# A change to a kernel

A Trainium2 kernel in raw Bass. Each change is traced through the code before it is run; then its result is given, and at the end why.

## The inputs

From the reference program:

~~~python
D_MODEL = 1024
BATCH = 1
SEQ = 512
DEPTH = 1
HEAD_DIM = 64
DIFF_HEADS = 4
DIFF_VDIM = 2 * HEAD_DIM
DIFF_WIDTH = DIFF_HEADS * DIFF_VDIM
DIL_HEADS = 4
DIL_WIDTH = DIL_HEADS * HEAD_DIM
DIL_WINDOWS = (128, 512, 2048)
DIL_DILATIONS = (1, 4, 16)
DIL_NKEYS = DIL_WINDOWS[0] // DIL_DILATIONS[0] + 1
MEM_HEADS = 4
MEM_WIDTH = MEM_HEADS * HEAD_DIM
N_MEM = 256
D_MIX = DIFF_WIDTH + DIL_WIDTH + MEM_WIDTH
C_DIFF_Q = 0
C_DIFF_K = C_DIFF_Q + DIFF_WIDTH
C_DIFF_V = C_DIFF_K + DIFF_WIDTH
C_DIL_Q = C_DIFF_V + DIFF_WIDTH
C_DIL_K = C_DIL_Q + DIL_WIDTH
C_DIL_V = C_DIL_K + DIL_WIDTH
C_MEM_Q = C_DIL_V + DIL_WIDTH
D_IN = C_MEM_Q + MEM_WIDTH
Q_BLOCK = 128
DIL_Q_BLOCK = 64
N_EXPERTS = 32
TOP_K = 4
D_FF = D_MODEL
SWIGLU_ALPHA = 1.702
SWIGLU_LIMIT = 7.0
MOE_BLOCK = 256
NORM_EPS = 1e-5
kernel_name = "hymba_diff_dilated_mem_moe_block"
_drawn_inputs = setup_inputs
def setup_inputs(seed: int = 0) -> dict:
    key = jax.random.key(seed)
    ks = jax.random.split(key, 18)
    f32 = jnp.float32
    def nrm(k, shape, scale):
        return jax.random.normal(k, shape, f32) * scale
    return {
        "x": nrm(ks[0], (BATCH, SEQ, D_MODEL), 1.0),
        "mem": nrm(ks[1], (BATCH, N_MEM, D_MODEL), 1.0),
        "attn_norm_g": 1.0 + nrm(ks[2], (DEPTH, D_MODEL), 0.02),
        "mem_norm_g": 1.0 + nrm(ks[3], (DEPTH, D_MODEL), 0.02),
        "w_in": nrm(ks[4], (DEPTH, D_MODEL, D_IN), D_MODEL ** -0.5),
        "diff_lambda_qk": nrm(ks[5], (DEPTH, 4, HEAD_DIM), 0.1),
        "diff_subln_g": 1.0 + nrm(ks[6], (DEPTH, DIFF_VDIM), 0.02),
        "w_mem_kv": nrm(ks[7], (DEPTH, D_MODEL, 2 * MEM_WIDTH), D_MODEL ** -0.5),
        "w_out": nrm(ks[8], (DEPTH, D_MIX, D_MODEL), D_MIX ** -0.5),
        "ffn_norm_g": 1.0 + nrm(ks[9], (DEPTH, D_MODEL), 0.02),
        "w_router": nrm(ks[10], (DEPTH, D_MODEL, N_EXPERTS), D_MODEL ** -0.5),
        "b_router": nrm(ks[11], (DEPTH, N_EXPERTS), 0.01),
        "w_gate_up": nrm(ks[12], (DEPTH, N_EXPERTS, D_MODEL, 2 * D_FF), D_MODEL ** -0.5),
        "b_gate_up": nrm(ks[13], (DEPTH, N_EXPERTS, 2 * D_FF), 0.01),
        "w_down": nrm(ks[14], (DEPTH, N_EXPERTS, D_FF, D_MODEL), D_FF ** -0.5),
        "b_down": nrm(ks[15], (DEPTH, N_EXPERTS, D_MODEL), 0.01),
        "final_norm_g": 1.0 + nrm(ks[16], (D_MODEL,), 0.02),
    }
def setup_inputs(seed=0):
    import zlib
    import numpy as np
    out = dict(_drawn_inputs(seed))
    spreads = {}
    factors = {'mem_norm_g': 6.366,
     'b_gate_up': 23.871,
     'b_down': 27.567,
     'final_norm_g': 8.171,
     'diff_lambda_qk': 3.029,
     'diff_subln_g': 6.07,
     'ffn_norm_g': 3.053,
     'b_router': 4.22}
    for name, (base, spread) in spreads.items():
        noise = np.random.default_rng([zlib.crc32(name.encode()), seed]).standard_normal(out[name].shape)
        drawn = base * np.exp(spread * noise) if base else spread * noise
        out[name] = __import__('jax').numpy.asarray(drawn.astype(out[name].dtype))
    for name, factor in factors.items():
        out[name] = (out[name] * factor).astype(out[name].dtype)
    return out
~~~

## The kernel

This version passes the check below. Parts that the changes do not touch are left out, as marked.

~~~python
import math
from contextlib import ExitStack
import numpy as np
import concourse.bass as bass
from concourse import mybir
F32 = mybir.dt.float32
F32R = mybir.dt.float32r
I32 = mybir.dt.int32
U32 = mybir.dt.uint32
ALU = mybir.AluOpType
ACT = mybir.ActivationFunctionType
AX_X = mybir.AxisListType.X
P = 128
D = 1024
KT = D // P
S = 512
NT = S // P
MEM = 256
DH = 64
HEADS = 4
DIL = ((128, 1), (512, 4), (2048, 16))
E = 32
TOPK = 4
FF = 1024
# ... lines 25 to 30 left out
UC = 512
HALF = KT // 2 * UC
# ... lines 33 to 36 left out
C_IDENT, C_TRI, C_ONES, C_IOTA = 0, P, 2 * P, 3 * P
# ... lines 38 to 41 left out
def position_tables():
    p = np.arange(P)[:, None]
    dist = p - (np.arange(S)[None, :] - (S - P))
    slopes = [2.0 ** (-8.0 * (i + 1) / 8) for i in range(8)]
    out = np.full((8, P, S), NEG, np.float32)
    for h in range(HEADS):
# ... lines 48 to 50 left out
        out[HEADS + h] = np.where(count > 0, term, NEG)
    return out.astype(np.float32)
def constants():
# ... lines 54 to 59 left out
    for t in range(NT):
        c[:, C_TOK + t] = t * P + p + 1
    c[:, C_IDLE] = S + p + 1
# ... lines 63 to 78 stand in the diff
    x_rows = x.rearrange("b (t p) d -> p (b t) d", p=P)
    mem_rows = mem.rearrange("b (t p) d -> p (b t) d", p=P)
    out_rows = out.rearrange("b (t p) d -> p (b t) d", p=P)
    h_dram = nc.dram_tensor("normed_rows", (S, D), F32).ap()
# ... lines 83 to 89 stand in the diff
    with ExitStack() as ctx:
        def sb(name, shape, dt):
            return ctx.enter_context(nc.sbuf_tensor(name, shape, dt))
        def sem(name):
            return ctx.enter_context(nc.semaphore(name))
        raw = sb("raw", [P, 6, HALF], F32)
        w_hi = sb("w_hi", [P, 4, HALF], F32R)
        w_lo = sb("w_lo", [P, 4, HALF], F32R)
        R = sb("turned", [P, 2 * KT * S], F32R)
        F = sb("arena", [P, 15360], F32)
        cst = sb("cst", [P, N_CONST], F32)
        gains = sb("gains", [P, 3 * KT + 1], F32)
        stat = sb("stat", [P, 8, 8], F32)
        nrm = sb("nrm", [P, 4, 16], F32)
        lamw = sb("lamw", [P, 8], F32)
        psum = [ctx.enter_context(nc.psum_tensor(f"bank{i}", [P, 512], F32)) for i in range(8)]
        ident = cst[:, C_IDENT:C_IDENT + P]
# ... lines 107 to 111 left out
        act_hi = R[:, 0:KT * S].rearrange("p (k s) -> p k s", k=KT)
        act_lo = R[:, KT * S:].rearrange("p (k s) -> p k s", k=KT)
        xr = F[:, 0:4096].rearrange("p (t d) -> p t d", t=NT)
        mr = F[:, 4096:6144].rearrange("p (t d) -> p t d", t=2)
        junk = F[:, 13312:14336]
        lam_in = F[:, 14336:14592].rearrange("p (a d) -> p a d", a=4)
        gain_rows = F[0:3 * KT + 1, 14592:14592 + P]
        qk = F[:, 0:7168].rearrange("p (i s) -> p i s", i=14)
        dil_v = F[:, 7168:8192].rearrange("p (t n) -> p t n", t=NT)
        mem_v = F[:, 8192:8704].rearrange("p (t n) -> p t n", t=2)
        mem_k = F[:, 8704:9216].rearrange("p (t n) -> p t n", t=2)
        pos = F[:, 9216:13312].rearrange("p (h u) -> p h u", h=8)
# ... lines 124 to 131 stand in the diff
        def small(n):
            at[0] += n
            assert at[0] <= 12288
            return F[:, at[0] - n:at[0]]
# ... lines 136 to 143 left out
        picked_slot = F[:, 9728:10240].rearrange("p (t k e) -> p t k e", t=NT, k=TOPK)
# ... lines 145 to 156 left out
        lane_hot = F[:, 12288:14336].rearrange("p (i s) -> p i s", i=NT * TOPK)
        blk_hot = F[:, 8192:10496].rearrange("p (i j b) -> p i j b", i=NT * TOPK, j=3)
        e_cmp = F[:, 8192:9728].rearrange("p (b e) -> p b e", b=MAX_BLOCKS)
        tabs = F[:, 14336:14336 + 8 * MAX_BLOCKS].rearrange("p (i b) -> p i b", i=8)
        tok_f, gate_t, exp_f, idle_f = (tabs[:, i, :] for i in range(4))
        sum_row_i = tabs[:, 4, :].bitcast(I32)
        tok_i = tabs[:, 5, :].bitcast(I32)
        exp_i = tabs[:, 6, :].bitcast(I32)
# ... lines 165 to 174 stand in the diff
        hx, lx = (R[:, i * D:(i + 1) * D].rearrange("p (k s) -> p k s", k=KT) for i in (0, 1))
        ha, la = (R[:, i * D:(i + 1) * D].rearrange("p (k s) -> p k s", k=KT) for i in (2, 3))
        bias = R[:, 4 * D:7 * D]
        pick = R[:, 7 * D:7 * D + P]
        pick_y = R[:, 7 * D + P:7 * D + 2 * P]
        gains_turned, gains_ready = sem("gains_turned"), sem("gains_ready")
        const_in, gains_in, mem_in, x_in, pos_in, lam_in_s = (
            sem(n) for n in ("const_in", "gains_in", "mem_in", "x_in", "pos_in", "lam_in_s"))
        raw_in = [sem(f"raw_in{i}") for i in range(6)]
        hi_ready, lo_ready, half_used = sem("hi_ready"), sem("lo_ready"), sem("half_used")
        dve_seq = sem("dve_seq")
        squares = sem("squares")
        normed = sem("normed")
        turn_in, turn_hi, turn_lo = sem("turn_in"), sem("turn_hi"), sem("turn_lo")
        proj_in, proj_out = sem("proj_in"), sem("proj_out")
# ... lines 190 to 197 stand in the diff
        ht_in, ht_out, lg_in, lg_out = sem("ht_in"), sem("ht_out"), sem("lg_in"), sem("lg_out")
        top_ready, gates_e = sem("top_ready"), sem("gates_e")
        gather_go, scatter_go = sem("gather_go"), sem("scatter_go")
        chosen_ready, rank_in, hot_ready, tab_in, tab_ready = (
            sem(n) for n in ("chosen_ready", "rank_in", "hot_ready", "tab_in", "tab_ready"))
        bias_in_s, bias_ready = sem("bias_in_s"), sem("bias_ready")
        idx_ready, h_in, y_sent, x1_sent = (sem(n) for n in ("idx_ready", "h_in", "y_sent", "x1_sent"))
        xtp_done, xhi_ready, xlo_ready = sem("xtp_done"), sem("xhi_ready"), sem("xlo_ready")
        atp_done, ahi_ready, alo_ready = sem("atp_done"), sem("ahi_ready"), sem("alo_ready")
        pick_ready, pick_y_ready, ybias_done = sem("pick_ready"), sem("pick_y_ready"), sem("ybias_done")
        gu_done, gu_free, gate_ready, sig_ready, prod_ready, act_ready = (
            sem(n) for n in ("gu_done", "gu_free", "gate_ready", "sig_ready", "prod_ready", "act_ready"))
        y_free = sem("y_free")
        gf_in, fin_in, fin_out = sem("gf_in"), [sem(f"fin_in{t}") for t in range(NT)], sem("fin_out")
        out_sent = sem("out_sent")
        tasks = attention_tasks()
        real = {t: i for i, t in enumerate(t for t in tasks if t and t[0] != "mix")}
        turned = {t: i for i, t in enumerate(t for t in tasks if t)}
        by_turn = list(turned)
# ... lines 217 to 224 stand in the diff
            return t is not None and t[0] != "mix"
        def n_keys(t):
            return MEM if t[0] == "mem" else P * (t[2] + 1)
# ... lines 228 to 251 stand in the diff
                eng.wait_ge(half_used, 2 * TILES[n][0] + 2)
            else:
                eng.wait_ge(proj_in, sum(not t[5] for t in TILES[:n + 1]))
# ... lines 255 to 260 left out
        def _(sp):
            sp.dma_start(mr, mem_rows).then_inc(mem_in, 16)
            sp.dma_start(cst[:, :], const).then_inc(const_in, 16)
            for i, g in enumerate((attn_norm_g, mem_norm_g, ffn_norm_g)):
                sp.dma_start(gain_rows[i * KT:(i + 1) * KT, :], g.rearrange("o (k p) -> (o k) p", p=P)).then_inc(gains_in, 16)
            sp.dma_start(gain_rows[3 * KT:, :], diff_subln_g).then_inc(gains_in, 16)
            def first_phase(half):
                u, k0 = half // 2, half % 2 * (KT // 2)
                sp.dma_start(raw[:, half % 4, :].rearrange("p (k n) -> p k n", k=KT // 2),
                             phase_a[u][:, k0:k0 + KT // 2, :]).then_inc(raw_in[half % 4], 16)
            first_phase(0)
            first_phase(1)
            sp.dma_start(xr, x_rows).then_inc(x_in, 16)
            for half in range(2, 2 * PHASE_A_UNITS):
                if half >= 4:
                    sp.wait_ge(lo_ready, half - 3)
# ... lines 277 to 284 stand in the diff
                        sp.wait_ge(lo_ready, 11 + 2 * m + h if b is None else b * 12 + (11 + 2 * m + h))
                    sp.dma_start(raw[:, raw_slot(m, h), :].rearrange("p (k n) -> p k n", k=KT // 2),
                                 gu_dram[bass.ds(e, 1), :, h * (KT // 2):(h + 1) * (KT // 2), c * UC:(c + 1) * UC]
                                 .rearrange("e p k n -> p (e k) n")).then_inc(raw_in[raw_slot(m, h)], 16)
            def down(e, c, m, b=None):
                for h in range(2):
                    sp.wait_ge(lo_ready, 11 + 2 * m + h if b is None else b * 12 + (11 + 2 * m + h))
                    k0 = c * (KT // 2) + h * (KT // 4)
                    sp.dma_start(raw[:, raw_slot(m, h), :].rearrange("p (k n) -> p k n", k=KT // 4),
                                 dn_dram[bass.ds(e, 1), :, k0:k0 + KT // 4, :]
                                 .rearrange("e p k n -> p (e k) n")).then_inc(raw_in[raw_slot(m, h)], 16)
            sp.wait_ge(lo_ready, 14)
            gate_up(0, 0, 0)
            sp.wait_ge(lo_ready, 16)
            gate_up(0, 1, 1)
            sp.wait_ge(mix_lo, 2 * NT)
# ... lines 301 to 307 stand in the diff
            gate_up(0, 3, 3)
            sp.wait_ge(tab_ready, 1)
            loops = sp.value_load(loops_i[0:1, :], min_val=E - 1, max_val=MAX_LOOPS)
            gate_up(sp.value_load(exp_i[0:1, 1:2], min_val=0, max_val=E - 1), 0, 4)
            down(0, 0, 5)
            with sp.Fori(1, loops) as b:
                before, e, after = (sp.value_load(exp_i[0:1, bass.ds(b + i, 1)], min_val=0, max_val=E - 1)
# ... lines 315 to 318 left out
                down(before, 1, 3, b)
                gate_up(after, 0, 4, b)
                down(e, 0, 5, b)
            before = sp.value_load(exp_i[0:1, bass.ds(loops - 1, 1)], min_val=0, max_val=E - 1)
            e = sp.value_load(exp_i[0:1, bass.ds(loops, 1)], min_val=0, max_val=E - 1)
            gate_up(e, 1, 0, loops)
            gate_up(e, 2, 1, loops)
            gate_up(e, 3, 2, loops)
            down(before, 1, 3, loops)
            down(e, 0, 4, loops)
# ... lines 329 to 338 stand in the diff
        def _(pool):
            pool.dma_start(lam_in, diff_lambda_qk.to_broadcast([P, 4, DH])).then_inc(lam_in_s, 16)
            pool.wait_ge(exp_done, NR)
            pool.dma_start(w_rt, w_router[0].rearrange("(k p) e -> p k e", p=P)).then_inc(router_in, 16)
            pool.dma_start(br_row, b_router).then_inc(router_in, 16)
            pool.wait_ge(normed, 6 + NT)
            pool.wait_ge(x1_sent, 16)
            pool.dma_start(sum_dram[S:ROWS, :], xn[:, 0, :]).then_inc(y_sent, 16)
            for i in range(2):
                pool.dma_start(F[i * E:(i + 1) * E, 0:2 * FF], b_gate_up[0]).then_inc(bias_in_s, 16)
# ... lines 349 to 354 stand in the diff
                n = n if isinstance(n, int) else pool.snap(n)
                pool.tensor_copy(idx_gather, tok_i[:, column]).then_inc(idx_ready, 1)
                pool.wait_ge(idx_ready, n)
                pool.sem_inc(gather_go, 1)
                pool.indirect_dma_start(h_row, None, h_dram,
# ... lines 360 to 364 left out
            def scatter(b, n_idx):
                copied, rows, sent = pool.snap(n_idx), pool.snap(b + 2), pool.snap(b * 16 + 16)
                pool.wait_ge(y_sent, sent)
                pool.tensor_copy(idx_scatter, sum_row_i[:, bass.ds(b, 1)]).then_inc(idx_ready, 1)
                pool.wait_ge(idx_ready, copied)
                pool.wait_ge(y_free, rows)
                pool.sem_inc(scatter_go, 1)
                pool.indirect_dma_start(sum_dram, bass.IndirectOffsetOnAxis(idx_scatter, 0),
                                        y_row, None, compute_op=ALU.add).then_inc(y_sent, 16)
# ... lines 374 to 379 left out
            pool.wait_ge(y_sent, loops * 16 + 32)
            pool.wait_ge(h_in, loops * 16 + 32)
        @block.scalar
        def _(a):
            def hi(half, slot, raw_ap, raw_sem, value):
                a.wait_ge(raw_sem, value)
                if not isinstance(half, int) or half >= 4:
                    a.wait_ge(half_used, half - 3)
                a.activation(w_hi[:, slot, :], raw_ap, ACT.Copy).then_inc(hi_ready, 1)
            def hi_a(half):
                hi(half, half % 4, raw[:, half % 4, :], raw_in[half % 4], 16 * (half // 4 + 1))
            def hi_m(m, h, b=None):
                half = 16 + 2 * m + h
# ... lines 393 to 395 left out
            def mean_square(src, col):
                a.activation(junk, src, ACT.Square, scale=1.0 / math.sqrt(D),
                             accum_out=nrm[:, 0, col:col + 1]).then_inc(squares, 1)
# ... lines 399 to 404 left out
            hi_a(1)
# ... lines 406 to 411 left out
            a.wait_ge(normed, 2)
            for t in range(NT):
                a.wait_ge(squares, 2 + t)
                mean_square(xr[:, t, :], t)
            a.wait_ge(lam_dots, 1)
            a.activation(lamw[:, 2:4], lamw[:, 0:2], ACT.Exp).then_inc(lam_exp, 1)
            hi_a(2)
            hi_a(3)
            def proj_evac(n, dst, width):
                wait_tile(a, n)
                a.activation(dst, psum[proj_bank(n)][:, 0:width], ACT.Copy).then_inc(proj_out, 1)
            for j in range(2):
                proj_evac(j, mem_k[:, j, :], MEM)
            for t in range(2):
                proj_evac(2 + t, mem_v[:, t, :], MEM)
            for k in range(KT):
# ... lines 428 to 441 stand in the diff
                    proj_evac(DONE[i], *dsts[DONE[i] - 4])
                if i in SPLIT:
                    hi_a(SPLIT[i])
                t = task(i - LAG_T)
                if t is not None:
                    ti = turned[t]
                    a.wait_ge(pt_in, ti + 1)
                    if t[0] == "mix":
                        src = psum[4 + ti % 2][:, :].rearrange("p (k s) -> p k s", k=4)
                        dst = act_hi[:, 4 * t[1]:4 * t[1] + 4, t[2] * P:(t[2] + 1) * P]
                        a.activation(dst, src, ACT.Copy,
                                     scale=g_mix if t[1] == 0 else 1.0).then_inc(pt_out, 1)
                    else:
                        r = real[t]
                        if r >= 2:
                            a.wait_ge(pv_done, r - 1)
                        n = n_keys(t)
                        a.activation(pt[:, r % 2, 0:n], psum[4 + ti % 2][:, 0:n], ACT.Copy).then_inc(pt_out, 1)
                t = task(i)
                if is_real(t):
                    r = real[t]
                    st = stat[:, r % 8, :]
                    n = n_keys(t)
                    a.wait_ge(max_done, r + 1)
                    if t[0] == "mem":
                        if r >= 2:
                            a.wait_ge(pt_in, turned_index(r - 2) + 1)
                        a.activation(probs[:, r % 2, 0, 0:n], psum[2 * (r % 2)][:, 0:n], ACT.Exp,
                                     bias=st[:, 2:3], scale=SCALE, accum_out=st[:, 4:5]).then_inc(exp_done, 1)
                    else:
                        branches = 2 if t[0] == "diff" else 1
                        for j in range(branches):
                            ins = a.activation(probs[:, r % 2, j, 0:n], probs[:, r % 2, j, 0:n], ACT.Exp,
                                               bias=st[:, 2 + j:3 + j], accum_out=st[:, 4 + j:5 + j])
                        ins.then_inc(exp_done, 1)
# ... lines 477 to 483 stand in the diff
                    a.wait_ge(ht_in, i + 1)
                    if t >= 2:
# ... lines 486 to 508 left out
            def y_out(used, column, sent):
                a.wait_ge(half_used, used)
                a.wait_ge(y_sent, sent)
# ... lines 512 to 580 left out
            turn_act(1, b * 2 + 2)
            hi_m(5, 1, b)
            y_out(b * 12 + (16 + 2 * 5 + 2), bass.ds(b, 1), b * 16 + 16)
# ... lines 584 to 590 stand in the diff
            def link(ins):
# ... lines 592 to 599 stand in the diff
                for _ in range(3):
                    link(v.scalar_tensor_tensor(out=t1, in0=y, scalar=-0.5, in1=y, op0=ALU.mult, op1=ALU.mult))
                    link(v.tensor_tensor(t2, t1, ms, ALU.mult))
                    link(v.scalar_tensor_tensor(out=y, in0=t2, scalar=1.5, in1=y, op0=ALU.add, op1=ALU.mult))
            def lo(half, slot, raw_ap):
                v.wait_ge(hi_ready, half + 1)
                v.tensor_tensor(w_lo[:, slot, :], raw_ap, w_hi[:, slot, :].bitcast(F32),
                                ALU.subtract).then_inc(lo_ready, 1)
            def lo_a(half):
                lo(half, half % 4, raw[:, half % 4, :])
            def lo_m(m, h, b=None):
                half = 16 + 2 * m + h
                lo(half if b is None else b * 12 + half, half % 4, raw[:, raw_slot(m, h), :])
            v.wait_ge(gains_turned, 1)
            link(v.tensor_copy(gains[:, :], psum[0][:, 0:3 * KT + 1]))
            v.tensor_scalar(g_mix, g_mix, 1.0 - LAM_INIT, None, ALU.mult).then_inc(gains_ready, 1)
            v.wait_ge(gains_ready, 1)
            v.wait_ge(squares, 2)
            rsqrt(2)
            for t in range(2):
                v.tensor_scalar(mr[:, t, :], mr[:, t, :], nrm[:, 1, t:t + 1], None, ALU.mult).then_inc(normed, 1)
            lo_a(0)
            lo_a(1)
            for k in range(KT):
                v.wait_ge(turn_hi, k + 1)
                v.scalar_tensor_tensor(out=act_lo[:, k, 0:MEM], in0=psum[k][:, 0:MEM], scalar=g_mem[:, k:k + 1],
                                       in1=act_hi[:, k, 0:MEM].bitcast(F32), op0=ALU.mult,
                                       op1=ALU.subtract).then_inc(turn_lo, 1)
            v.wait_ge(lam_in_s, 16)
            for j in range(2):
                link(v.tensor_tensor_reduce(lam_in[:, 2 * j, :], lam_in[:, 2 * j, :], lam_in[:, 2 * j + 1, :],
                                            1.0, 0.0, ALU.mult, ALU.add, lamw[:, j:j + 1]))
            v.tensor_copy(lamw[:, 6:8], lamw[:, 0:2]).then_inc(lam_dots, 1)
            v.wait_ge(squares, 2 + NT)
            rsqrt(NT)
            for t in range(NT):
                v.tensor_scalar(xr[:, t, :], xr[:, t, :], nrm[:, 1, t:t + 1], None, ALU.mult).then_inc(normed, 1)
# ... lines 637 to 640 left out
            link(v.tensor_scalar(lamw[:, 5:6], lamw[:, 4:5], LAM_INIT, None, ALU.subtract))
            for k in range(KT):
                v.wait_ge(turn_hi, KT + k + 1)
# ... lines 644 to 650 stand in the diff
                r = real[t]
                st = stat[:, r % 8, :]
                n = n_keys(t)
                v.wait_ge(sc_ready, r + 1)
                if t[0] == "mem":
                    link(v.tensor_reduce(st[:, 0:1], psum[2 * (r % 2)][:, 0:n], AX_X, ALU.max))
                    v.tensor_scalar(st[:, 2:3], st[:, 0:1], -SCALE, None, ALU.mult).then_inc(max_done, 1)
                    return
                if r >= 2:
                    v.wait_ge(pt_in, turned_index(r - 2) + 1)
                branches = 2 if t[0] == "diff" else 1
                table = t[1] if t[0] == "diff" else HEADS + t[1]
                for j in range(branches):
                    link(v.tensor_tensor_reduce(probs[:, r % 2, j, 0:n], psum[2 * (r % 2) + j][:, 0:n],
                                                pos[:, table, S - n:S], SCALE, NEG, ALU.add, ALU.max,
                                                st[:, j:j + 1]))
                v.tensor_scalar(st[:, 2:2 + branches], st[:, 0:branches], -1.0, None,
                                ALU.mult).then_inc(max_done, 1)
            def combine(t):
                r = real[t]
                st = stat[:, r % 8, :]
                n = n_keys(t)
                v.wait_ge(exp_done, r + 1)
                if t[0] != "diff":
# ... lines 675 to 677 left out
                link(v.tensor_scalar(st[:, 7:8], st[:, 7:8], lamw[:, 5:6], None, ALU.mult))
                p1, p2 = probs[:, r % 2, 0, 0:n], probs[:, r % 2, 1, 0:n]
                link(v.tensor_scalar(p1, p1, st[:, 6:7], None, ALU.mult))
                v.scalar_tensor_tensor(out=p1, in0=p2, scalar=st[:, 7:8], in1=p1, op0=ALU.mult,
                                       op1=ALU.add).then_inc(prob_ready, 1)
            mixes = [0]
            def finish(t):
                if t[0] == "mix":
                    ti = turned[t]
                    mixes[0] += 1
                    v.wait_ge(pt_out, ti + 1)
                    src = psum[4 + ti % 2][:, :].rearrange("p (k s) -> p k s", k=4)
                    part = (slice(None), slice(4 * t[1], 4 * t[1] + 4), slice(t[2] * P, (t[2] + 1) * P))
                    v.scalar_tensor_tensor(out=act_lo[part], in0=src, scalar=g_mix if t[1] == 0 else 1.0,
                                           in1=act_hi[part].bitcast(F32), op0=ALU.mult,
                                           op1=ALU.subtract).then_inc(mix_lo, 1)
                    return
                kind, h, qb = t
                r = real[t]
# ... lines 697 to 726 stand in the diff
                    add_residual(DONE[i])
                if is_real(task(i)):
                    soft(task(i))
                if is_real(task(i - 1)):
                    combine(task(i - 1))
                if task(i - LAG_V) is not None:
                    finish(task(i - LAG_V))
                if i in SPLIT:
                    lo_a(SPLIT[i])
            v.wait_ge(router_in, 32)
            v.tensor_tensor(w_rt, w_rt, g_ffn.unsqueeze(2).to_broadcast([P, KT, E]), ALU.mult).then_inc(router_g, 1)
# ... lines 738 to 744 stand in the diff
                link(v.max(top[:, t, :], lg[:, t, :]))
                link(v.max_index(top_i[:, t, :], top[:, t, :], lg[:, t, :]))
                if t < NT - 1:
                    lo_m(t // 2, t % 2)
            v.tensor_scalar(ntop, top[:, :, 0], -1.0, None, ALU.mult).then_inc(top_ready, 1)
            link(v.tensor_copy(top_f, top_i))
            link(v.tensor_tensor(picked, iota[:, 0:E].unsqueeze(1).unsqueeze(1).to_broadcast([P, NT, TOPK, E]),
                                 top_f[:, :, 0:TOPK].unsqueeze(3).to_broadcast([P, NT, TOPK, E]), ALU.is_equal))
            link(v.tensor_tensor(chosen, picked[:, :, 0, :], picked[:, :, 1, :], ALU.add))
            link(v.tensor_tensor(chosen, chosen, picked[:, :, 2, :], ALU.add))
            v.tensor_tensor(chosen, chosen, picked[:, :, 3, :], ALU.add).then_inc(chosen_ready, 1)
# ... lines 756 to 759 left out
            link(v.tensor_scalar(n_blk, count, float(P), 1.0, ALU.is_gt, ALU.add))
            for j in (2, 3):
                link(v.scalar_tensor_tensor(out=n_blk, in0=count, scalar=float(P * j), in1=n_blk,
                                            op0=ALU.is_gt, op1=ALU.add))
# ... lines 764 to 809 left out
            v.wait_ge(bias_in_s, 64)
# ... lines 811 to 839 left out
            def clamp(c, n):
# ... lines 841 to 846 left out
                v.scalar_tensor_tensor(out=prod_c[:, c % 2, :], in0=up_c[:, c % 2, :], scalar=1.0,
                                       in1=gate_c[:, c % 2, :], op0=ALU.add, op1=ALU.mult).then_inc(prod_ready, 1)
            def activate(c, n):
                v.wait_ge(sig_ready, n)
                v.wait_ge(prod_ready, n)
                v.tensor_tensor(act[:, c * 256:(c + 1) * 256], prod_c[:, c % 2, :], sig_c[:, c % 2, :],
                                ALU.mult).then_inc(act_ready, 1)
# ... lines 854 to 933 left out
            turn_act(1, b * 2 + 2)
            lo_m(5, 1, b)
            v.wait_ge(gf_in, 16)
# ... lines 937 to 943 stand in the diff
            def three(bank, a, b, first=False, last=False):
                pe.matmul(bank, a[0], b[0], start=first, stop=False)
                pe.matmul(bank, a[0], b[1], start=False, stop=False)
                return pe.matmul(bank, a[1], b[0], start=False, stop=last)
            def w_part(slot, c0, c1):
                return w_hi[:, slot, c0:c1], w_lo[:, slot, c0:c1]
            def project(n, part=None):
                u, width, turned_out, c0, s0, is_last = TILES[n]
                bank = psum[proj_bank(n)][:, 0:width]
                for k in range(KT) if part is None else range(part * (KT // 2), (part + 1) * (KT // 2)):
                    half = 2 * u + k // 4
                    at0 = k % 4 * UC + c0
                    if k % 4 == 0:
                        pe.wait_ge(lo_ready, half + 1)
                    if turned_out:
                        ins = three(bank, w_part(half % 4, at0, at0 + P),
                                    (act_hi[:, k, s0:s0 + width], act_lo[:, k, s0:s0 + width]), k == 0, k == KT - 1)
                    else:
                        ins = three(bank, (act_hi[:, k, s0:s0 + P], act_lo[:, k, s0:s0 + P]),
                                    w_part(half % 4, at0, at0 + width), k == 0, k == KT - 1)
                    if is_last and k == 3:
                        ins.then_inc(half_used, 1)
                if part != 0:
                    ins.then_inc(half_used if is_last else proj_in, 1)
            def fill(n, part):
                if part != 1:
                    if n < N_IN:
                        pe.wait_ge(proj_out, n)
                    else:
                        pe.wait_ge(mix_lo, NT + (n - N_IN) // 2 + 1)
                        if proj_bank(n) == 0:
                            pe.wait_ge(exp_done, NR)
                        elif n == N_IN:
                            pe.wait_ge(proj_out, n)
                        else:
                            pe.wait_ge(wo_done, n - N_IN)
# ... lines 980 to 982 left out
            pe.transpose(psum[0][:, 0:3 * KT + 1], gain_rows, ident[0:3 * KT + 1, 0:3 * KT + 1]).then_inc(gains_turned, 1)
            pe.wait_ge(gains_ready, 1)
            pe.wait_ge(normed, 2)
            for k in range(KT):
                for t in range(2):
                    ins = pe.transpose(psum[k][:, t * P:(t + 1) * P], mr[:, t, k * P:(k + 1) * P], ident)
# ... lines 989 to 992 left out
            pe.wait_ge(normed, 6)
            pe.wait_ge(proj_out, 4)
            for k in range(KT):
                for t in range(NT):
                    ins = pe.transpose(psum[k][:, t * P:(t + 1) * P], xr[:, t, k * P:(k + 1) * P], ident)
                ins.then_inc(turn_in, 1)
            pe.wait_ge(turn_lo, 2 * KT)
            for n in range(4, N_DENSE):
                if n >= 8:
                    pe.wait_ge(proj_out, n - 3)
                project(n)
            pe.wait_ge(proj_out, N_DENSE)
            for i in range(ALL_STEPS):
                t = task(i)
# ... lines 1007 to 1017 stand in the diff
                            rows = slice(j * DH, (j + 1) * DH)
                            ins = pe.matmul(psum[2 * (r % 2) + j][:, 0:n], qk[rows, h, q0:q0 + P],
                                            qk[rows, 4 + h, 0:n], start=True, stop=True)
                    else:
                        rows = slice(h % 2 * DH, (h % 2 + 1) * DH)
                        q_tile, keys = (8, qk[rows, 10 + h // 2, 0:n]) if kind == "dil" \
                            else (12, mem_k[rows, h // 2, :])
                        ins = pe.matmul(psum[2 * (r % 2)][:, 0:n], qk[rows, q_tile + h // 2, q0:q0 + P], keys,
# ... lines 1026 to 1029 left out
                t = task(i - LAG_T)
                if t is not None:
                    ti = turned[t]
# ... lines 1033 to 1047 stand in the diff
                        for kb in range(n_keys(t) // P):
                            ins = pe.transpose(psum[4 + ti % 2][:, kb * P:(kb + 1) * P],
                                               probs[:, r % 2, 0, kb * P:(kb + 1) * P], ident)
                    ins.then_inc(pt_in, 1)
                t = task(i - LAG_V)
                if is_real(t):
# ... lines 1054 to 1061 stand in the diff
                                  "dil": dil_v[:, kb, h * DH:(h + 1) * DH],
                                  "mem": mem_v[:, kb % 2, h * DH:(h + 1) * DH]}[kind]
                        ins = pe.matmul(psum[out_bank(r)][:, 0:P if kind == "diff" else DH],
                                        pt[:, r % 2, kb * P:(kb + 1) * P], values,
                                        start=kb == 0, stop=kb == nb - 1)
                    ins.then_inc(pv_done, 1)
            pe.wait_ge(exp_done, NR)
            pe.wait_ge(out_done, NR)
            pe.wait_ge(router_in, 32)
            pe.wait_ge(router_g, 1)
            for t in range(NT):
                pe.wait_ge(normed, 6 + t + 1)
                for q in range(2):
# ... lines 1075 to 1077 left out
                    for k in range(4):
                        ins = pe.transpose(psum[i % 4][:, k * P:(k + 1) * P],
                                           xn[:, t, (4 * q + k) * P:(4 * q + k + 1) * P], ident)
# ... lines 1081 to 1101 left out
            def half_in(m, h, b):
                half = 16 + 2 * m + h
                pe.wait_ge(lo_ready, half + 1 if b is None else b * 12 + (half + 1))
                return half % 4
            def gate_up(m, c, b, n_free, rows=None, n_pick=None, turns=None):
                pe.wait_ge(gu_free, n_free)
                for h in range(2):
                    slot = half_in(m, h, b)
                    if rows is not None:
                        pe.wait_ge(xlo_ready, rows[h])
# ... lines 1112 to 1128 left out
            def turn_acts(q, n):
                pe.wait_ge(act_ready, n)
                for k in range(4):
                    c0 = (4 * q + k) * P
# ... lines 1133 to 1141 left out
            def down(m, u, b, n_act, turn=None):
                pe.wait_ge(alo_ready, n_act)
                for h in range(2):
                    slot = half_in(m, h, b)
                    for kk in range(2):
                        k = 4 * u + 2 * h + kk
                        for c in range(2):
                            at0 = kk * D + c * 512
# ... lines 1150 to 1202 left out
~~~

## The check

Each version is built for the chip and then run in the instruction-level simulator with its race detector on. The run must end, and the outputs must be finite and agree with the reference within bounds. A version can fail by a data race, a semaphore race, a deadlock, NaN or inf, wrong values, a read of memory that it has not written, or a refusal by the build. The simulator fills memory that was never written with NaN and refuses most reads of bytes that still belong to an earlier tile.

## Change 1, to the kernel above

~~~diff
--- before.py
+++ after.py
@@ -63,16 +63,14 @@
     c[:, C_ROWMOD] = np.where(p < 2 * E, p % E, -1)
     return c
 def attention_tasks():
-    tasks = [("diff", h, qb) for qb in range(NT) for h in range(HEADS)]
-    late = []
-    for qb in range(NT):
-        heads = [(kind, h, qb) for kind in ("dil", "mem") for h in range(HEADS)]
-        if qb == 0:
-            tasks += heads[:2] + [("mix", 0, t) for t in range(NT)] + heads[2:]
-        else:
-            tasks += heads[:1] + late + heads[1:]
-        late = [("mix", 1, qb)]
-    return tasks + [None] + late
+    short = [[(kind, h, qb) for kind in ("dil", "mem") for h in range(HEADS)] for qb in range(NT)]
+    diff = [[("diff", h, qb) for h in range(HEADS)] for qb in range(NT)]
+    tasks = short[0] + short[1] + short[2]
+    tasks += short[3][:2] + [("mix", 1, 0)] + short[3][2:5] + [("mix", 1, 1)] + short[3][5:]
+    tasks += diff[0][:2] + [("mix", 1, 2)] + diff[0][2:] + diff[1][:2] + [("mix", 1, 3), ("mix", 0, 0)] + diff[1][2:]
+    for qb in (2, 3):
+        tasks += diff[qb][:2] + [("mix", 0, qb - 1)] + diff[qb][2:]
+    return tasks + [None, ("mix", 0, NT - 1)]
 def hymba_layer(nc, x, mem, attn_norm_g, mem_norm_g, w_in, diff_lambda_qk, diff_subln_g, w_mem_kv,
                 w_out, ffn_norm_g, w_router, b_router, w_gate_up, b_gate_up, w_down, b_down,
                 final_norm_g, const, postab, out):
@@ -83,7 +81,7 @@
     sum_dram = nc.dram_tensor("sum_rows", (ROWS, D), F32).ap()
     def weight_columns(w, c):
         return w.rearrange("(k p) n -> p k n", p=P)[:, :, c * UC:(c + 1) * UC]
-    phase_a = [weight_columns(w_mem_kv[0], 0)] + [weight_columns(w_in[0], c) for c in range(5)] \
+    phase_a = [weight_columns(w_mem_kv[0], 0)] + [weight_columns(w_in[0], c) for c in (3, 4, 0, 1, 2)] \
         + [weight_columns(w_out[0], c) for c in range(2)]
     gu_dram = w_gate_up[0].rearrange("e (k p) n -> e p k n", p=P)
     dn_dram = w_down[0].rearrange("e (k p) n -> e p k n", p=P)
@@ -124,8 +122,8 @@
         probs = F[:, 13312:15360].rearrange("p (i j s) -> p i j s", i=2, j=2)
         diff_v = raw[:, 4, :].rearrange("p (t n) -> p t n", t=NT)
         pt = raw[:, 5, 0:1024].rearrange("p (i s) -> p i s", i=2)
-        mix = raw[:, 5, 1024:2048].rearrange("p (i n) -> p i n", i=2)
-        xn = F[:, 4096:8192].rearrange("p (t d) -> p t d", t=NT)
+        xn = F[:, 0:4096].rearrange("p (t d) -> p t d", t=NT)
+        xr2 = F[:, 4096:8192].rearrange("p (t d) -> p t d", t=NT)
         hT = F[:, 8192:10240].rearrange("p (i k s) -> p i k s", i=2, k=KT)
         w_rt = F[:, 10240:10496].rearrange("p (k e) -> p k e", k=KT)
         at = [10496]
@@ -165,10 +163,10 @@
         loops_i = tabs[:, 7, 0:1].bitcast(I32)
         idx_gather = F[:, 15000:15001].bitcast(I32)
         idx_scatter = F[:, 15001:15002].bitcast(I32)
-        bias_in = F[0:2 * E, 0:3 * FF]
-        h_row = F[:, 4096:5120]
-        act = F[:, 5120:6144]
-        y_row = F[:, 6144:7168]
+        bias_in = F[0:2 * E, 4096:4096 + 3 * FF]
+        h_row = F[:, 0:1024]
+        act = F[:, 1024:2048]
+        y_row = F[:, 2048:3072]
         gate_c, up_c, prod_c, sig_c = (F[:, 7168 + 512 * i:7680 + 512 * i].rearrange("p (i n) -> p i n", i=2)
                                        for i in range(4))
         g_final = F[:, 9728:10752]
@@ -190,8 +188,8 @@
         lam_dots, lam_exp, lam_ready = sem("lam_dots"), sem("lam_exp"), sem("lam_ready")
         sc_ready, max_done, exp_done, prob_ready = (
             sem(n) for n in ("sc_ready", "max_done", "exp_done", "prob_ready"))
-        pt_in, pt_out, mix_lo, pv_done, out_done = (
-            sem(n) for n in ("pt_in", "pt_out", "mix_lo", "pv_done", "out_done"))
+        pt_in, pt_out, mix_lo, pv_done, out_done, rows_normed = (
+            sem(n) for n in ("pt_in", "pt_out", "mix_lo", "pv_done", "out_done", "rows_normed"))
         x_again, wo_done, x1_ready = sem("x_again"), sem("wo_done"), sem("x1_ready")
         rows_out = sem("rows_out")
         router_in, router_g = sem("router_in"), sem("router_g")
@@ -217,8 +215,12 @@
         NR, NTURN = len(real), len(turned)
         LAG_T, LAG_V = 2, 3
         STEPS = len(tasks) + LAG_V
+        N_SHORT = 2 * HEADS * NT
+        LAST_BANK1 = N_SHORT - 5
         def out_bank(r):
-            return 1 if r > HEADS * NT and r % 2 else 6
+            return 1 if r <= LAST_BANK1 and r % 2 else 6
+        def out_bank_before(r):
+            return max((q for q in range(r) if out_bank(q) == out_bank(r)), default=None)
         def task(i):
             return tasks[i] if 0 <= i < len(tasks) else None
         def is_real(t):
@@ -228,24 +230,30 @@
         def turned_index(r):
             return turned[list(real)[r]]
         TILES = [(0, MEM, True, 0, 0), (0, MEM, True, P, 0), (0, MEM, False, MEM, 0), (0, MEM, False, MEM, P)]
-        for u in (1, 2, 3, 4):
-            TILES += [(u, 512, False, 0, t * P) if u == 3 else (u, S, True, t * P, 0) for t in range(NT)]
-        TILES += [(5, 256, False, 0, t * P) for t in range(NT)] + [(5, S, True, 256 + j * P, 0) for j in range(2)]
+        TILES += [(1, S, True, j * P, 0) for j in range(4)]
+        N_DENSE = len(TILES)
+        TILES += [(2, 256, False, 0, 0)] + [(2, S, True, 256 + j * P, 0) for j in range(2)]
+        TILES += [(2, 256, False, 0, t * P) for t in range(1, NT)]
+        TILES += [(u, S, True, h * P, 0) for u in (3, 4) for h in range(HEADS)]
+        TILES += [(5, 512, False, 0, t * P) for t in range(NT)]
         N_IN = len(TILES)
-        N_DENSE = 16
+        DIL_V, MEM_Q, DIFF_K, DIFF_V = (8, 11, 12, 13), (9, 10), (18, 19, 20, 21), (22, 23, 24, 25)
         TILES += [(u, 512, False, 0, t * P) for t in range(NT) for u in (6, 7)]
         TILES = [t + (all(other[0] != t[0] for other in TILES[n + 1:]),) for n, t in enumerate(TILES)]
         def proj_bank(n):
             return n % 4 if n < N_DENSE else 0 if n == len(TILES) - 1 else 7
         FILL, at_step = {}, 0
+        V_STEPS = [24, 25, 27, 29, 32, 34, 37, 39]
         for n in range(N_DENSE, len(TILES)):
             if n >= N_IN:
-                at_step = max(at_step, tasks.index(("mix", 1, (n - N_IN) // 2)) + LAG_V + 1)
+                at_step = max(at_step, tasks.index(("mix", 0, (n - N_IN) // 2)) + LAG_V + 1)
             for part in ((None,) if TILES[n][1] == 256 else (0, 1)):
+                if n in DIFF_V:
+                    at_step = V_STEPS[2 * (n - DIFF_V[0]) + part]
                 FILL[at_step] = (n, part)
                 at_step += 1
         DONE = {i + 1: n for i, (n, part) in FILL.items() if part != 0}
-        SPLIT = {1: 10, 3: 11, 9: 12, 11: 13, 17: 14, 19: 15}
+        SPLIT = {1: 6, 3: 7, 9: 8, 11: 9, 17: 10, 19: 11, 26: 12, 28: 13, 41: 14, 43: 15}
         ALL_STEPS = max(STEPS, max(DONE) + 1)
         def wait_tile(eng, n):
             if TILES[n][5]:
@@ -277,8 +285,8 @@
                 first_phase(half)
                 if half == 3:
                     sp.dma_start(pos, postab.rearrange("h p u -> p h u")).then_inc(pos_in, 16)
-            sp.wait_ge(pt_in, turned[("mix", 0, NT - 1)] + 1)
-            sp.dma_start(xr, x_rows).then_inc(x_again, 16)
+            sp.wait_ge(pt_in, turned[("mix", 1, NT - 1)] + 1)
+            sp.dma_start(xr2, x_rows).then_inc(x_again, 16)
             def gate_up(e, c, m, b=None):
                 for h in range(2):
                     if b is not None or 2 * m + h >= 6:
@@ -301,7 +309,7 @@
             sp.wait_ge(pv_done, NR)
             gate_up(0, 2, 2)
             sp.wait_ge(wo_done, 2 * NT)
-            sp.dma_start(sum_dram[0:S, :].rearrange("(t p) d -> p t d", p=P), xr).then_inc(x1_sent, 16)
+            sp.dma_start(sum_dram[0:S, :].rearrange("(t p) d -> p t d", p=P), xr2).then_inc(x1_sent, 16)
             for t in range(NT):
                 sp.wait_ge(normed, 6 + t + 1)
                 sp.dma_start(h_dram[t * P:(t + 1) * P, :], xn[:, t, :]).then_inc(rows_out, 16)
@@ -329,10 +337,10 @@
             down(e, 1, 5, loops)
             sp.wait_ge(y_sent, loops * 16 + 32)
             for t in range(NT):
-                sp.dma_start(xr[:, t, :], sum_dram[t * P:(t + 1) * P, :]).then_inc(fin_in[t], 16)
+                sp.dma_start(xr2[:, t, :], sum_dram[t * P:(t + 1) * P, :]).then_inc(fin_in[t], 16)
             for t in range(NT):
                 sp.wait_ge(fin_out, t + 1)
-                sp.dma_start(out_rows[:, t, :], xr[:, t, :]).then_inc(out_sent, 16)
+                sp.dma_start(out_rows[:, t, :], xr2[:, t, :]).then_inc(out_sent, 16)
             sp.wait_ge(rows_out, 16 * NT)
             sp.wait_ge(out_sent, 16 * NT)
         @block.gpsimd
@@ -349,6 +357,7 @@
                 pool.dma_start(F[i * E:(i + 1) * E, 2 * FF:3 * FF], b_down[0]).then_inc(bias_in_s, 16)
             pool.wait_ge(tab_ready, 1)
             pool.wait_ge(rows_out, 16 * NT)
+            pool.wait_ge(y_sent, 16)
             pool.dma_start(g_final, final_norm_g.unsqueeze(0).to_broadcast([P, D])).then_inc(gf_in, 16)
             loops = pool.value_load(loops_i[0:1, :], min_val=E - 1, max_val=MAX_LOOPS)
             def gather(column, n):
@@ -428,14 +437,13 @@
                 a.wait_ge(turn_in, KT + k + 1)
                 a.activation(act_hi[:, k, :], psum[k][:, :], ACT.Copy,
                              scale=g_attn[:, k:k + 1]).then_inc(turn_hi, 1)
-            n = 4
-            dsts = [(qk[:, i, :], S) for i in range(8)] + [(diff_v[:, t, :], 512) for t in range(NT)]
-            dsts += [(qk[:, 8 + i, :], S) for i in range(4)]
-            dsts += [(dil_v[:, t, :], 256) for t in range(NT)] + [(qk[:, 12 + i, :], S) for i in range(2)]
+            dsts = [(qk[:, 8 + i, :], S) for i in range(4)]
+            dsts += [(dil_v[:, 0, :], 256)] + [(qk[:, 12 + i, :], S) for i in range(2)]
+            dsts += [(dil_v[:, t, :], 256) for t in range(1, NT)]
+            dsts += [(qk[:, i, :], S) for i in range(8)] + [(diff_v[:, t, :], 512) for t in range(NT)]
+            hi_a(4)
+            hi_a(5)
             for n in range(4, N_DENSE):
-                if n % 4 == 0:
-                    hi_a(n // 2 + 2)
-                    hi_a(n // 2 + 3)
                 proj_evac(n, *dsts[n - 4])
             for i in range(STEPS):
                 if DONE.get(i, N_IN) < N_IN:
@@ -477,7 +485,7 @@
             for t in range(NT):
                 a.wait_ge(wo_done, 2 * t + 2)
                 a.wait_ge(squares, 6 + t)
-                mean_square(xr[:, t, :], t)
+                mean_square(xr2[:, t, :], t)
             for t in range(NT):
                 for q in range(2):
                     i = 2 * t + q
@@ -584,7 +592,7 @@
             for t in range(NT):
                 a.wait_ge(fin_in[t], 16)
                 a.wait_ge(squares, 10 + t)
-                mean_square(xr[:, t, :], t)
+                mean_square(xr2[:, t, :], t)
         @block.vector
         def _(v):
             seq = [0]
@@ -592,8 +600,8 @@
                 seq[0] += 1
                 ins.then_inc(dve_seq, 1)
                 v.wait_ge(dve_seq, seq[0])
-            def rsqrt(n):
-                ms, y, t1, t2 = (nrm[:, i, 0:n] for i in range(4))
+            def rsqrt(n, c0=0):
+                ms, y, t1, t2 = (nrm[:, i, c0:c0 + n] for i in range(4))
                 link(v.tensor_scalar(ms, ms, EPS, None, ALU.add))
                 link(v.tensor_scalar(t1.bitcast(I32), ms.bitcast(I32), 1, None, ALU.arith_shift_right))
                 link(v.tensor_scalar(y.bitcast(I32), t1.bitcast(I32), -1, 0x5F3759DF, ALU.mult, ALU.add))
@@ -644,7 +652,7 @@
                 v.scalar_tensor_tensor(out=act_lo[:, k, :], in0=psum[k][:, :], scalar=g_attn[:, k:k + 1],
                                        in1=act_hi[:, k, :].bitcast(F32), op0=ALU.mult,
                                        op1=ALU.subtract).then_inc(turn_lo, 1)
-            for half in range(4, 10):
+            for half in range(4, 6):
                 lo_a(half)
             v.wait_ge(pos_in, 16)
             def soft(t):
@@ -697,30 +705,28 @@
                 o = psum[out_bank(r)]
                 v.wait_ge(pv_done, r + 1)
                 if kind != "diff":
-                    if qb >= 2 and (kind, h) == ("dil", 0):
-                        v.wait_ge(pt_in, turned[("mix", 1, qb - 2)] + 1)
-                    at0 = 256 * (kind == "mem") + h * DH
-                    v.tensor_scalar(mix[:, qb % 2, at0:at0 + DH], o[:, 0:DH], stat[:, r % 8, 6:7], None,
-                                    ALU.mult).then_inc(out_done, 1)
+                    at0 = qb * P + h % 2 * DH
+                    v.tensor_scalar(qk[:, (8 if kind == "dil" else 12) + h // 2, at0:at0 + DH], o[:, 0:DH],
+                                    stat[:, r % 8, 6:7], None, ALU.mult).then_inc(out_done, 1)
                     return
                 mine = qk[:, h, qb * P:(qb + 1) * P]
+                col = qb * HEADS + h
                 link(v.tensor_copy(mine, o[:, 0:P]))
-                ins = v.tensor_tensor_reduce(o[:, P:2 * P], mine, mine, 1.0 / P, 0.0, ALU.mult, ALU.add,
-                                             nrm[:, 0, h * NT + qb:h * NT + qb + 1])
-                if (h, qb) != (HEADS - 1, NT - 1):
-                    ins.then_inc(out_done, 1)
+                v.tensor_tensor_reduce(o[:, P:2 * P], mine, mine, 1.0 / P, 0.0, ALU.mult, ALU.add,
+                                       nrm[:, 0, col:col + 1]).then_inc(out_done, 1)
+                if h != HEADS - 1:
                     return
-                link(ins)
-                rsqrt(HEADS * NT)
-                rows = qk[:, 0:HEADS, :].rearrange("p h (q d) -> p (h q) d", q=NT)
-                v.tensor_tensor(rows, rows, nrm[:, 1, :].unsqueeze(2).to_broadcast([P, HEADS * NT, P]),
-                                ALU.mult).then_inc(out_done, 1)
+                v.wait_ge(out_done, r + 1)
+                rsqrt(HEADS, qb * HEADS)
+                rows = qk[:, 0:HEADS, qb * P:(qb + 1) * P]
+                v.tensor_tensor(rows, rows, nrm[:, 1, qb * HEADS:(qb + 1) * HEADS].unsqueeze(2)
+                                .to_broadcast([P, HEADS, P]), ALU.mult).then_inc(rows_normed, 1)
             def add_residual(n):
                 if n == N_IN:
                     v.wait_ge(x_again, 16)
                 wait_tile(v, n)
                 c, t = (n - N_IN) % 2, (n - N_IN) // 2
-                half_row = xr[:, t, c * 512:(c + 1) * 512]
+                half_row = xr2[:, t, c * 512:(c + 1) * 512]
                 v.tensor_tensor(half_row, psum[proj_bank(n)][:, :], half_row, ALU.add).then_inc(wo_done, 1)
             for i in range(ALL_STEPS):
                 if DONE.get(i, 0) >= N_IN:
@@ -738,7 +744,7 @@
             v.wait_ge(squares, 6 + NT)
             rsqrt(NT)
             for t in range(NT):
-                v.tensor_scalar(xn[:, t, :], xr[:, t, :], nrm[:, 1, t:t + 1], None, ALU.mult).then_inc(normed, 1)
+                v.tensor_scalar(xn[:, t, :], xr2[:, t, :], nrm[:, 1, t:t + 1], None, ALU.mult).then_inc(normed, 1)
             for t in range(NT):
                 v.wait_ge(lg_in, t + 1)
                 link(v.tensor_copy(lg[:, t, :], psum[4 + t][:, 0:E]))
@@ -937,7 +943,7 @@
             v.wait_ge(squares, 10 + NT)
             rsqrt(NT)
             for t in range(NT):
-                v.scalar_tensor_tensor(out=xr[:, t, :], in0=xr[:, t, :], scalar=nrm[:, 1, t:t + 1], in1=g_final,
+                v.scalar_tensor_tensor(out=xr2[:, t, :], in0=xr2[:, t, :], scalar=nrm[:, 1, t:t + 1], in1=g_final,
                                        op0=ALU.mult, op1=ALU.mult).then_inc(fin_out, 1)
         @block.tensor
         def _(pe):
@@ -1007,11 +1013,13 @@
                 if is_real(t):
                     kind, h, qb = t
                     r = real[t]
-                    if r == HEADS * NT:
-                        pe.wait_ge(proj_out, N_IN)
+                    if qb == 0 and kind != "dil":
+                        pe.wait_ge(proj_out, (MEM_Q[h // 2] if kind == "mem" else DIFF_K[h]) + 1)
                     n = n_keys(t)
                     if r >= 2:
                         pe.wait_ge(exp_done, r - 1)
+                    if r == N_SHORT:
+                        pe.wait_ge(out_done, LAST_BANK1 + 1)
                     q0 = qb * P
                     if kind == "diff":
                         for j in range(2):
@@ -1033,15 +1041,17 @@
                     if ti >= 2:
                         before = by_turn[ti - 2]
                         if before[0] == "mix":
-                            pe.wait_ge(mix_lo, NT * before[1] + before[2] + 1)
+                            pe.wait_ge(mix_lo, NT * (1 - before[1]) + before[2] + 1)
                         else:
                             pe.wait_ge(pt_out, ti - 1)
                     if t[0] == "mix":
-                        last_head = ("diff", HEADS - 1, NT - 1) if t[1] == 0 else ("mem", HEADS - 1, t[2])
-                        pe.wait_ge(out_done, real[last_head] + 1)
-                        for k in range(4):
-                            rows = mix[:, t[2] % 2, k * P:(k + 1) * P] if t[1] else qk[:, k, t[2] * P:(t[2] + 1) * P]
-                            ins = pe.transpose(psum[4 + ti % 2][:, k * P:(k + 1) * P], rows, ident)
+                        if t[1]:
+                            pe.wait_ge(out_done, real[("mem", HEADS - 1, t[2])] + 1)
+                        else:
+                            pe.wait_ge(rows_normed, t[2] + 1)
+                        for k, i_qk in enumerate((8, 9, 12, 13) if t[1] else range(HEADS)):
+                            ins = pe.transpose(psum[4 + ti % 2][:, k * P:(k + 1) * P],
+                                               qk[:, i_qk, t[2] * P:(t[2] + 1) * P], ident)
                     else:
                         r = real[t]
                         pe.wait_ge(prob_ready, r + 1)
@@ -1054,8 +1064,10 @@
                     kind, h, qb = t
                     r = real[t]
                     pe.wait_ge(pt_out, turned[t] + 1)
-                    if r >= 1:
-                        pe.wait_ge(out_done, r if r <= HEADS * NT else r - 1)
+                    if out_bank_before(r) is not None:
+                        pe.wait_ge(out_done, out_bank_before(r) + 1)
+                    if h == 0 and kind != "mem":
+                        pe.wait_ge(proj_out, (DIL_V if kind == "dil" else DIFF_V)[qb] + 1)
                     nb = n_keys(t) // P
                     for kb in range(nb):
                         values = {"diff": diff_v[:, kb, h * P:(h + 1) * P],
~~~

### Trace

Step 1. The hunks in order.
- `attention_tasks`: short tasks (dil, mem) first, then diff, with mixes spread between.
- `phase_a`: w_in columns reordered to 3, 4, 0, 1, 2.
- Views: `mix` removed from `raw` slot 5; `xn` moves to F[0:4096]; new `xr2` at F[4096:8192].
- `bias_in` moves to F[0:64, 4096:7168]; `h_row`, `act`, `y_row` move to F[0:3072].
- New semaphore `rows_normed`; `N_SHORT`, `LAST_BANK1`, `out_bank`, `out_bank_before`.
- `TILES`, `N_DENSE`, `FILL`, `V_STEPS`, `SPLIT` rebuilt.
- SP: reload into `xr2` after mix(1,3); x1, final loads and stores use `xr2`.
- Pool: an added `wait_ge(y_sent, 16)` before `g_final`.
- ACT: new `dsts`, halves 4 and 5 before the dense tiles, `mean_square` on `xr2`.
- DVE: `rsqrt(n, c0)`, `lo_a` 4 to 5, dil/mem outputs into `qk`, per-block normalisation, `xr2` in the residual and final stages.
- PE: new waits on `proj_out`, `out_done`, `rows_normed`; mix transposes read `qk`.

Step 2. Task table. Short blocks 0 to 2 fill indices 0-23. Index 26 is mix(1,0), 30 mix(1,1), 36 mix(1,2), 41 mix(1,3), 42 mix(0,0), 47 mix(0,1), 52 mix(0,2), 56 mix(0,3), 55 None. Thus NR = 48, STEPS = 60, N_SHORT = 32, LAST_BANK1 = 27. The first diff head is r = 32 at index 34.

Step 3. Tiles: 4-7 give `qk` 8-11, tile 8 `dil_v` 0, 9-10 `qk` 12-13, 11-13 `dil_v` 1-3, 14-21 `qk` 0-7, 22-25 `diff_v`. That matches `dsts` (22 entries) and the column order: unit 1 is w_in column block 3, the dil q and k. N_IN = 26, 34 tiles in all.
FILL: tile 8 at step 0, 9 at 1-2, 13 at 7, 14 at 8-9, 21 at 22-23, 22 at 24-25, 23 at 27/29, 24 at 32/34, 25 at 37/39, 26 at 46-47, 33 at 62-63. ALL_STEPS = 65.

Step 4. Can a mix overwrite `act_hi` while projections still read it? mix(1,0) is evacuated into `act_hi[:, 4:8, 0:128]` after its transposes at PE step 28; tile 22, the last reader of rows 0-127, ends at step 25. mix(1,1) transposes at 32 against tile 23 at 29; mix(1,2) at 38 against 34; mix(1,3) at 43 against 39. The Trainium skill's TensorE page says matmuls complete in program order, and `a.wait_ge(pt_in, ti + 1)` is met after those. Closed.

Step 5. Do the split halves deadlock? Half 8 at ACT step 9 needs `half_used` 5, given by tile 13 at PE step 7. Half 12 at 26 needs 9, from tile 21 part 0 at 22. Half 14 at 41 needs 11, from tile 25 part 0 at 37; half 15 at 43 needs 12, from part 1 at 39. Tile 14 at step 8 needs halves 6 and 7, split at steps 1 and 3. The producers all lie earlier, so no cycle.

Step 6. The data waits. mem head 0 at PE step 4 needs `proj_out` 10, tile 9 leaving at ACT step 3. mem head 2 at step 6 needs 11, tile 10 at ACT step 5. dil PV of block 1 at step 11 needs 12, tile 11 at ACT step 6. diff PV of block 3 at step 53 needs 26, evacuated at ACT step 40. All are met.

Step 7. PSUM. In the short phase scores use banks 0 and 2, so bank 1 may hold odd PV results; r = 32 takes bank 1 for scores after `out_done` 28, that is r = 27. From r = 28 all PV use bank 6, and `out_bank_before` waits for r - 1, which DVE finishes one step earlier. Bank 7 fills wait for `proj_out` n, then `wo_done`. Bank 0 for tile 33 waits `exp_done` NR. No two engines meet.

Step 8. Is an output written over a query still needed? dil head 0 writes `qk[:, 8, 0:64]`, which also holds head 1's queries. Head 1's scores are at PE step 1, before head 0's PV at step 3 that raises `pv_done`. For mem heads 0 and 1 of block 3 the scores are at 29 and 31, and the first PV at 32. Closed by PE order plus `v.wait_ge(pv_done, r + 1)`.

Step 9. `rows_normed`: block 0's last diff head (index 38) finishes at DVE step 41, mix(0,0) transposes at PE step 44; the last pair is 57 and 58. The reduction's own `out_done` is waited on before `rsqrt(HEADS, qb * HEADS)`, and each rsqrt ends in `link`. `mix_lo` order is (1,0)..(1,3),(0,0)..(0,3), which `NT * (1 - before[1])` counts and `NT + (n - N_IN) // 2 + 1` expects.

Step 10. `xr2` covers `qk` 8-13 and `dil_v`. SP waits for `pt_in` of mix(1,3), after every short PV and that mix's own transposes. `xn` covers `qk` 0-7 and is written only after the squares that follow `wo_done` 8, so after the last mix. Both closed.

Step 11. Who writes the moved `bias_in`? The view is now `F[0:2 * E, 4096:4096 + 3 * FF]`, but the Pool DMAs remain:
`pool.dma_start(F[i * E:(i + 1) * E, 0:2 * FF], b_gate_up[0])` and `pool.dma_start(F[i * E:(i + 1) * E, 2 * FF:3 * FF], b_down[0])`.
They write partitions 0-63, columns 0-3071. Those bytes were the dead x1 rows before; now they are `xn[:, 0:3, :]`.

Step 12. Is that write ordered after the readers of `xn`? Pool waits only `normed` 10 and `x1_sent` 16. Directly before, it issues `pool.dma_start(sum_dram[S:ROWS, :], xn[:, 0, :]).then_inc(y_sent, 16)`, and the printed lines hold no wait between that and the bias loads. The Trainium skill's DMA page says two DMAs, even through the same queue, are ordered only by a completion semaphore. The added `pool.wait_ge(y_sent, 16)` stands after the loads.
SP reads `xn[:, t, :]` into `h_dram`, and Pool's `wait_ge(rows_out, 16 * NT)` also comes after. PE transposes `xn` starting from `normed` 7, and no wait ties Pool to those. All three readers are therefore unordered with the writes.

Step 13. Further consequence: DVE after `v.wait_ge(bias_in_s, 64)` would find residual rows under the `bias_in` view, since nothing loads biases to column 4096. Its uses are in lines left out. That would give finite wrong values, but later.

Step 14. Weighing. The attention reordering closes. The bias loads overwrite live `xn` with no ordering on any schedule, and this is met before the wrong bias values could reach an output. The forecast is a data race in SBUF between Pool's bias DMAs and the readers of `xn`; wrong values would rank second.

Verdict before the run: it fails with a data race (chance of passing: 3 in 100).

### Result

The version failed with a data race.

~~~text
RaceCondition: Single-core race (core 0)
WRITE(arena) without proper synchronization with prior op READ(arena) that updates y_sent to 16, but this WRITE only waited on y_sent >= 0. Both are SDMA packets (numbered per (queue, engine) ring, over the whole run, in the order their producers registered them): prior is packets on SWDGE queue 0 (qPoolDynamic) engines 0,1,2,3,4,5,6,7,8,9,10,11,12,13,14,15 (#3 on engine 0); current is packets on SWDGE queue 0 (qPoolDynamic) engines 0,1,2,3,4,5,6,7,8,9,10,11,12,13,14,15 (#4 on engine 0): the two DMAs spray these bytes over their engines differently (or the simulator does not know which engine  [cut]
Prior Instruction I-462 :  PL DMACopy wait:S[x1_sent]>=16 out=[dt.float32@sum_rows_set+524288:[[1024, 128], [1, 1024]]] in=[dt.float32@arena_set:[[15360, 128], [1, 1024]]] queue=qPoolDynamic mode=Copy oob_is_err=True cce_op=AluOpType.bypass single_packet=False ant_dge_precooked=False  update:S[y_sent]+=16
Current Instruction I-463 :  PL DMACopy out=[dt.float32@arena_set:[[15360, 32], [1, 2048]]] in=[dt.float32@in_b_gate_up_dram_set:[[2048, 32], [1, 2048]]] queue=qPoolDynamic mode=Copy oob_is_err=True cce_op=AluOpType.bypass single_packet=False ant_dge_precooked=False  update:S[bias_in_s]+=16
~~~

## Trying a fix

Steps 11 and 12 found it: I-462 is the Pool read of `xn[:, 0, :]` that raises `y_sent` to 16; I-463 is the `b_gate_up` load still aimed at columns 0-2047. Both bias loads need the 4096 offset of `bias_in`, which also cures step 13. The message is cut.

~~~diff
--- before.py
+++ after.py
@@ -354,6 +354,6 @@
             pool.dma_start(sum_dram[S:ROWS, :], xn[:, 0, :]).then_inc(y_sent, 16)
             for i in range(2):
-                pool.dma_start(F[i * E:(i + 1) * E, 0:2 * FF], b_gate_up[0]).then_inc(bias_in_s, 16)
-                pool.dma_start(F[i * E:(i + 1) * E, 2 * FF:3 * FF], b_down[0]).then_inc(bias_in_s, 16)
+                pool.dma_start(bias_in[i * E:(i + 1) * E, 0:2 * FF], b_gate_up[0]).then_inc(bias_in_s, 16)
+                pool.dma_start(bias_in[i * E:(i + 1) * E, 2 * FF:3 * FF], b_down[0]).then_inc(bias_in_s, 16)
             pool.wait_ge(tab_ready, 1)
             pool.wait_ge(rows_out, 16 * NT)
~~~

The loads now fill columns 4096-7167, clear of `xn`. There they replace `xr2` rows whose DVE and ACT reads precede `normed` 10 and whose store precedes `x1_sent` 16; Pool waits for both. The four increments still total 64. The added `y_sent` wait guards the later gather into `h_row`. The remaining risk is a left-out line using the moved columns, or a slicing refusal on the partition-limited view; both look small. Chance of passing: 85 in 100.

The patched version passed the check.

The run confirms that the check ends cleanly with both bias loads going through `bias_in`; the patched version was not run on a chip. The patch cures the fault, adds no wait and takes back no part of the change. The run did not test the two replaced lines separately, and no printed Pool line still loads biases to the old columns.

## Why change 1 failed

The rule is on the Trainium skill's DMA page: the full count of a DMA's completion semaphore shows that its data has landed, and nothing orders DMAs across engines.

Before the change the same bias loads wrote old `xr` rows. `x1_sent` covered their DMA read and `normed` 10 the vector reads, while `xn` lay from column 4096 on.

On a chip this overwrite would do harm (not run).

The trace in hindsight. The forecast was right, by the right cause. Steps 11 and 12 decided it.

Three slips change nothing. Step 7 says that from r = 28 "`out_bank_before` waits for r - 1"; for r = 28 it gives 26, since 27 used bank 1, and r - 1 holds from 29. Step 12's "Pool waits only `normed` 10 and `x1_sent` 16" omits the earlier `pool.wait_ge(exp_done, NR)`, which orders none of these readers. Step 12's sentence that two DMAs, even through the same queue, are ordered only by a completion semaphore is too wide: within one ring, that is one queue of one engine, a later packet's write does come after an earlier packet's read. The message says that these two DMAs spread the bytes over their engines differently, or that the simulator does not know the engine, so that order does not cover this pair.

Step 13's second fault is absent from the patched version, since both loads now fill the bytes that the view names; its consumer lines are left out, as the step said. The passing run also supports the attention steps, 4 to 10, in the simulator.

To carry over. When a change moves a buffer view, search for accesses that spell the old columns literally, and move with the view each access that belongs to it. For every write, find which buffer last held the bytes that it now reaches, and check that the waits before the write cover that buffer's readers.
